# A change to a kernel

A Trainium2 kernel in Tile. Each change is traced through the code before it is run; then its result is given, and at the end why.

## The inputs

From the reference program:

~~~python
D_MODEL = 1024
BATCH = 1
SEQ = 256
DEPTH = 2
HEAD_DIM = 64
ROPE_THETA = 10000.0
RET_HEADS = 4
RET_DK = 64
RET_DV = 64
RET_CHUNK = 128
SWA_Q_HEADS = 6
SWA_KV_HEADS = 2
SWA_WINDOW = 128
SWA_BLOCK = 128
MLA_HEADS = 6
MLA_Q_RANK = 384
MLA_KV_RANK = 256
MLA_NOPE = 64
MLA_ROPE = 32
MLA_V = 64
MLA_BLOCK = 128
RET_W = RET_HEADS * RET_DV
SWA_W = SWA_Q_HEADS * HEAD_DIM
MLA_W = MLA_HEADS * MLA_V
D_MIX = RET_W + SWA_W + MLA_W
IN_SIZES = (
    RET_HEADS * RET_DK,
    RET_HEADS * RET_DK,
    RET_W,
    RET_W,
    SWA_Q_HEADS * HEAD_DIM,
    SWA_KV_HEADS * HEAD_DIM,
    SWA_KV_HEADS * HEAD_DIM,
    MLA_Q_RANK,
    MLA_KV_RANK,
    MLA_ROPE,
)
IN_COLS = sum(IN_SIZES)
N_EXPERTS = 16
N_GROUPS = 4
EXPERTS_PER_GROUP = N_EXPERTS // N_GROUPS
TOP_K = 2
D_EXPERT = 256
DEEPNORM_ALPHA = (2 * DEPTH) ** 0.25
DEEPNORM_BETA = (8 * DEPTH) ** -0.25
LN_EPS = 1e-5
RMS_EPS = 1e-6
NEG_INF = -1e30
N_HEADS = 8
N_KV_HEADS = 2
GQA_GROUP = N_HEADS // N_KV_HEADS
def setup_inputs(seed=0):
    out = dict(first_inputs(seed))
    for name, value in second_inputs(seed + 1).items():
        if name != "x":
            out[name + "_2"] = value
    return out
def setup_inputs(seed=0):
    import zlib
    import numpy as np
    out = dict(_drawn_inputs(seed))
    spreads = {}
    factors = {'ret_gn_w': 8.0,
     'swa_sinks': 8.0,
     'mla_q_norm_w': 5.607,
     'mla_kv_norm_w': 5.541,
     'b_gate_2': 8.0,
     'attn_sink_2': 23.925}
    for name, (base, spread) in spreads.items():
        noise = np.random.default_rng([zlib.crc32(name.encode()), seed]).standard_normal(out[name].shape)
        drawn = base * np.exp(spread * noise) if base else spread * noise
        out[name] = __import__('jax').numpy.asarray(drawn.astype(out[name].dtype))
    for name, factor in factors.items():
        out[name] = (out[name] * factor).astype(out[name].dtype)
    return out
~~~

## The kernel

This version passes the check below. Parts that the changes do not touch are left out, as marked.

~~~python
import math
from collections import namedtuple
from contextlib import ExitStack
import numpy as np
import concourse.bass as bass
import concourse.tile as tile
from concourse import mybir
from concourse._compat import with_exitstack
F32 = mybir.dt.float32
F32R = mybir.dt.float32r
BF16 = mybir.dt.bfloat16
I32 = mybir.dt.int32
AF = mybir.ActivationFunctionType
ALU = mybir.AluOpType
PSUM = bass.MemoryType.PSUM
P = 128
T = 256
D = 1024
KT = 8
NL = 2
NE = 16
DFF = 2816
NF = DFF // P
ALPHA = float((2 * NL) ** 0.25)
LN_EPS = 1e-5
RMS_EPS = 1e-6
NEG = -1e30
RAW = 2048
PIECE = 1024
GATES_AHEAD = 4
TAIL = 3
WARM = (24, 12, 60, 20)
LAG = 2
AFFINE_AT = (5, 7, 9, 11)
SCORES_AHEAD = 1
POOL_STEPS = ((0, 1, 2, 3, 4, 5, 19, 21, 27, 29, 31), (0, 2, 4, 5, 6, 7), (0, 1, 2, 3, 4, 5), (0, 1, 2, 3, 4, 5), (0, 1, 2, 3, 4, 5))
PHASE = {"cq": 0, "gu": 1, "f1w1": 2, "qk2": 3, "f2w1": 4}
SWA_PERM = [0, 3, 1, 4, 2, 5]
GQA_PERM = [0, 4, 1, 5, 2, 6, 3, 7]
ROT_ORDER = [*range(8), *range(16, 40), *range(8, 16), *range(40, 64)]
OUT_ORDER = [5, 6, 7, 0, 1, 2, 3, 4]
def recipe():
    segs = []
    def wide(name, l, kts, n):
        for kt in kts:
            segs.append((name, l, kt * P, 0, n))
    def blocks(name, l, nkt, bs):
        for b in bs:
            for kt in range(nkt):
                segs.append((name, l, kt * P, b * P, P))
    for l in range(NL):
        if l == 0:
            for kt in range(0, 8, 2):
                wide("cq", l, range(kt, kt + 2), 384)
                segs.append(None)
        else:
            wide("cq", l, range(8), 384)
        wide("ckv", l, range(8), 288)
# ... lines 59 to 65 left out
        wide("wo", l, OUT_ORDER, D)
        segs.append(None)
        for e in range(NE):
            wide("gu", l * NE + e, range(8), 512)
            wide("dn", l * NE + e, range(2), D)
            segs.append(None)
    def ffn(i, l):
        for f in range(NF):
            blocks(f"f{i}w1", l, 8, [f])
            blocks(f"f{i}w3", l, 8, [f])
            wide(f"f{i}w2", l, [f], D)
# ... lines 77 to 80 left out
        for kt in range(8):
# ... lines 82 to 96 left out
    tiles = []
    cur, piece, width = [], [], 0
    def close_piece():
        nonlocal piece
        if piece:
            cur.append(piece)
            piece = []
    def close_tile():
        nonlocal cur, width
        close_piece()
        if cur:
            tiles.append(cur)
        cur, width = [], 0
# ... lines 110 to 169 left out
    tiles, total = layout()
# ... lines 171 to 179 left out
COLS = {}
# ... lines 181 to 188 left out
NCOLS = _n
REPS = {}
# ... lines 191 to 197 left out
NREPS = _n
ROWS = ["ln1_g", "ln1_b", "ln2_g", "ln2_b"]
# ... lines 200 to 219 left out
def constants():
# ... lines 221 to 234 left out
    def tables(period, half, inv):
        cs = np.ones((P, T), f)
        sn = np.zeros((P, T), f)
        ang = (pos[:, None] * inv[None, :]).astype(f)
        for m in range(P):
            d = m % period % half
            if d < len(inv):
                cs[m] = np.cos(ang[:, d])
                sn[m] = np.sin(ang[:, d]) * (-1.0 if m % period < half else 1.0)
        return [cs, sn]
# ... lines 245 to 262 left out
    c["cb1"] = np.concatenate(
        [kpe] + tables(64, 32, inv64) + [np.tile(g(ang32).T, (8, 1)) for g in (np.cos, np.sin)]
        + [zero, tri, upper, tri, dec.reshape(P, 4 * 384)],
        axis=1,
# ... lines 267 to 278 left out
        axis=1,
# ... lines 280 to 282 left out
class Weights:
    def __init__(self, nc, raw, pieces, flat):
        self.nc, self.raw, self.pieces, self.flat = nc, raw, pieces, flat
        self.tiles = layout()[0]
        self.loaded = []
        self.phase, self.step = 0, 0
        self.segs = self._run()
    def fill(self):
        off, w, t = self.tiles.pop(0)
        r = self.raw.tile([P, RAW], F32, name="raw", tag="raw")
        self.nc.sync.dma_start(out=r[:, :w], in_=self.flat[off : off + w * P].rearrange("(p c) -> p c", p=P))
        self.loaded.append((r, t))
    def _run(self):
        nc = self.nc
        while self.tiles or self.loaded:
# ... lines 298 to 301 left out
            for p in t:
# ... lines 303 to 308 left out
                hi = self.pieces.tile([P, PIECE], F32R, name="whi", tag="whi")
                lo = self.pieces.tile([P, PIECE], F32R, name="wlo", tag="wlo")
# ... lines 311 to 322 left out
    def pool_steps(self):
        return () if self.phase is None else POOL_STEPS[self.phase]
    def next(self, name):
        s, hi, lo = next(self.segs)
        assert s[0] == name, (s, name)
        return hi, lo
@with_exitstack
def build(ctx: ExitStack, tc: tile.TileContext, ap, tap=None, parts=("b1", "b2")):
    nc = tc.nc
    V, S, G, TE = nc.vector, nc.scalar, nc.gpsimd, nc.tensor
    tap = tap or (lambda name, t: None)
    cst = ctx.enter_context(tc.tile_pool(name="cst", bufs=1))
    rawp = ctx.enter_context(tc.tile_pool(name="rawp", bufs=6))
    piecep = ctx.enter_context(tc.tile_pool(name="piecep", bufs=5))
    t16 = ctx.enter_context(tc.tile_pool(name="t16", bufs=2))
    tok = ctx.enter_context(tc.tile_pool(name="tok", bufs=2))
    tiny = ctx.enter_context(tc.tile_pool(name="tiny", bufs=2))
    ps = ctx.enter_context(tc.tile_pool(name="ps", bufs=2, space=PSUM))
    def bank(tag, name):
        return ps.tile([P, 512], F32, name=name, tag=tag, bufs={"acc": 4, "mm": 2, "tr": 2}[tag])
    cperm = cst.tile([P, ap["cperm"].shape[1]], F32, name="cperm")
    cols = cst.tile([P, NCOLS], F32, name="cols")
    reps = cst.tile([P, NREPS], F32, name="reps")
    rw = cst.tile([P, KT, NE], F32, name="rw")
# ... lines 347 to 349 left out
    keyw = cperm[:, 924:928]
    cntw = cst.tile([P, 268], BF16, name="cntw")
    rb5 = cst.tile([P, NE], F32, name="rb5")
    zeros = cst.tile([P, 256], BF16, name="zeros")
    G.memset(zeros, 0.0)
    def col(name, l, j=None):
        o, w = COLS[name, l]
        return cols[:, o : o + w] if j is None else cols[:, o + j : o + j + 1]
    def rep(name, l):
        o, w = REPS[name, l]
        return reps[:, o : o + w]
    W = Weights(nc, rawp, piecep, ap["wflat"])
    def junk():
        return tiny.tile([P, 512], BF16, name="junk", tag="junk", bufs=1)
    def mm(out, lhsT, rhs, start, stop):
        return TE.matmul(out, lhsT=lhsT, rhs=rhs, start=start, stop=stop)
    def mm3(out, a, b, start, stop):
        mm(out, a[0], b[0], start, False)
        mm(out, a[0], b[1], False, False)
        mm(out, a[1], b[0], False, stop)
    def keep_clock(n):
        o = bank("mm", "idle")
        for _ in range(n):
            mm(o[:, :256], zeros[:, :P], zeros, True, True)
    def gemm_wide(name, x, nk, outs, order=None, nseg=1, tail=1):
        groups = [[i] for i in range(nk - tail)] + [list(range(nk - tail, nk))]
        for group in groups:
            ws = [[W.next(name) for s in range(nseg)] for i in group]
            for t in range(2):
                for i, w in zip(group, ws):
                    kt = order[i] if order else i
                    xa = tuple(h[:, kt, t * P : (t + 1) * P] for h in x[:2])
                    for s in range(nseg):
                        for o, c0, c1 in outs[t][s::nseg]:
                            mm3(o, xa, (w[s][0][:, c0:c1], w[s][1][:, c0:c1]), i == 0, i == nk - 1)
    def gemm_block(name, x, nk, out):
        for kt in range(nk):
            w = W.next(name)
            mm3(out, w, tuple(h[:, kt, :] for h in x[:2]), kt == 0, kt == nk - 1)
    def gemm_halves(name, x, nk, out):
        for kt in range(nk):
            hi, lo = W.next(name)
            mm(out, hi, x.both[:, :, kt, :], kt == 0, False)
            mm(out[:, :T], lo, x.high[:, kt, :], False, kt == nk - 1)
    def rsqrt_n(x, r, n, factor):
        i = tiny.tile([P, n], I32, name="rvi", tag="rv_i", bufs=2)
        y = tiny.tile([P, n], F32, name="rvy", tag="rv_y", bufs=2)
        a = tiny.tile([P, n], F32, name="rva", tag="rv_a", bufs=2)
        b = tiny.tile([P, n], F32, name="rvb", tag="rv_b", bufs=2)
        c1 = 0.703952253
        k = 1.0 / (c1 * c1)
        V.tensor_single_scalar(out=i, in_=x.bitcast(I32), scalar=1, op=ALU.arith_shift_right)
        V.tensor_scalar(out=y.bitcast(I32), in0=i, scalar1=-1.0, scalar2=float(0x5F1FFFF9), op0=ALU.mult, op1=ALU.add)
        V.tensor_tensor(out=a, in0=y, in1=y, op=ALU.mult)
        V.tensor_tensor(out=a, in0=a, in1=x, op=ALU.mult)
        V.scalar_tensor_tensor(out=b, in0=a, scalar=-2.38924456, in1=y, op0=ALU.add, op1=ALU.mult)
        V.tensor_tensor(out=a, in0=b, in1=b, op=ALU.mult)
        V.tensor_tensor(out=a, in0=a, in1=x, op=ALU.mult)
        V.scalar_tensor_tensor(out=y, in0=a, scalar=-k * 10.0 / 3.0, in1=a, op0=ALU.add, op1=ALU.mult)
        V.scalar_tensor_tensor(out=y, in0=y, scalar=5.0 * k * k, in1=b, op0=ALU.add, op1=ALU.mult)
        V.tensor_scalar(out=r, in0=y, scalar1=-c1 * 0.375 / (k * k) * factor, scalar2=None, op0=ALU.mult)
    def rsqrt(x, name, factor=1.0):
        i = tiny.tile([P, 1], I32, name=name + "i", tag="rs_i", bufs=4)
        y = tiny.tile([P, 1], F32, name=name + "y", tag="rs_y", bufs=4)
        a = tiny.tile([P, 1], F32, name=name + "a", tag="rs_a", bufs=4)
        y1 = tiny.tile([P, 1], F32, name=name + "y1", tag="rs_y1", bufs=4)
        r = tiny.tile([P, 1], F32, name=name + "r", tag="rs_r", bufs=8)
        V.tensor_single_scalar(out=i, in_=x.bitcast(I32), scalar=1, op=ALU.arith_shift_right)
        V.tensor_scalar(out=y.bitcast(I32), in0=i, scalar1=-1.0, scalar2=float(0x5F1FFFF9), op0=ALU.mult, op1=ALU.add)
        c1 = 0.703952253
        k = 1.0 / (c1 * c1)
        V.scalar_tensor_tensor(out=a, in0=y, scalar=x, in1=y, op0=ALU.mult, op1=ALU.mult)
        V.scalar_tensor_tensor(out=y1, in0=a, scalar=-2.38924456, in1=y, op0=ALU.add, op1=ALU.mult)
        V.scalar_tensor_tensor(out=a, in0=y1, scalar=x, in1=y1, op0=ALU.mult, op1=ALU.mult)
        V.scalar_tensor_tensor(out=y, in0=a, scalar=-k * 10.0 / 3.0, in1=a, op0=ALU.add, op1=ALU.mult)
        V.scalar_tensor_tensor(out=a, in0=y, scalar=5.0 * k * k, in1=y1, op0=ALU.add, op1=ALU.mult)
        V.tensor_scalar(out=r, in0=a, scalar1=-c1 * 0.375 / (k * k) * factor, scalar2=None, op0=ALU.mult)
        return r
    def split_evac(hi, lo, src, scale=None):
        if scale is None:
            S.copy(hi, src)
            V.tensor_tensor(out=lo, in0=src, in1=hi.bitcast(F32), op=ALU.subtract)
        else:
            S.activation(out=hi, in_=src, func=AF.Copy, scale=scale)
            V.scalar_tensor_tensor(
                out=lo, in0=src, scalar=scale, in1=hi.bitcast(F32), op0=ALU.mult, op1=ALU.subtract
            )
    def new_hl(name):
        t = t16.tile([P, 2, KT, T], F32R, name=name, tag="t16")
        return Split(t[:, 0], t[:, 1], t)
    def transpose_scaled(xn, hl, gain):
        hi, lo = hl.high, hl.low
        for k2 in range(KT // 2):
            tr = bank("tr", "trx")
            for j in range(2):
                kt = 2 * k2 + j
                for t in range(2):
                    TE.transpose(tr[:, j * T + t * P : j * T + (t + 1) * P], xn[:, t, kt * P : (kt + 1) * P], ident)
            for j in range(2):
                kt = 2 * k2 + j
                split_evac(hi[:, kt, :], lo[:, kt, :], tr[:, j * T : (j + 1) * T], gain[:, kt : kt + 1])
    def rms_T(h, gain, name, work, hl=None):
        if hl is None:
            hl = new_hl("xT_" + name)
            transpose_scaled(h, hl, gain)
        rs = [rms_scale(h, t, name) for t in range(2)]
        o = bank("tr", "rrow")
        for t in range(2):
            dg = work.tile([P, P], F32, name="dg", tag="dg", bufs=2)
            V.tensor_scalar(out=dg, in0=ident, scalar1=rs[t], scalar2=None, op0=ALU.mult)
            mm(o[:, t * P : (t + 1) * P], ones, dg, True, True)
        row = work.tile([P, T], F32, name="row", tag="row", bufs=2)
        S.copy(row, o[:, :T])
        return hl, rs, row
    def rms_scale(h, t, name):
        ss = tiny.tile([P, 2], F32, name="ss_" + name, tag="ss")
        for n in range(2):
            S.activation(out=junk(), in_=h[:, t, n * 512 : (n + 1) * 512], func=AF.Square, accum_out=ss[:, n : n + 1])
        m = tiny.tile([P, 1], F32, name="ms_" + name, tag="ms")
        V.tensor_scalar(out=m, in0=ss[:, 0:1], scalar1=ss[:, 1:2], scalar2=D * RMS_EPS, op0=ALU.add, op1=ALU.add)
        return rsqrt(m, name + str(t), D**0.5)
    def ln_stats(r, t, name):
        st = tiny.tile([P, 2, 6], F32, name="st_" + name, tag="bnst")
        mv = tiny.tile([P, 2], F32, name="mv_" + name, tag="bnmv")
        for n in range(2):
            V.bn_stats(out=st[:, n, :], in_=r[:, t, n * 512 : (n + 1) * 512])
        V.bn_aggr(out=mv, in_=st)
        ve = tiny.tile([P, 1], F32, name="ve_" + name, tag="bnve")
        V.tensor_scalar(out=ve, in0=mv[:, 1:2], scalar1=LN_EPS, scalar2=None, op0=ALU.add)
        return mv[:, 0:1], rsqrt(ve, name + str(t))
    def ln_hat(r, name):
        xh = tok.tile([P, 2, D], F32, name="xh_" + name, tag="tok")
        for t in range(2):
            mu, rs = ln_stats(r, t, name)
            nb = tiny.tile([P, 1], F32, name="nb_" + name, tag="bnnb")
            V.scalar_tensor_tensor(out=nb, in0=mu, scalar=-1.0, in1=rs, op0=ALU.mult, op1=ALU.mult)
            S.activation(out=xh[:, t, :512], in_=r[:, t, :512], func=AF.Identity, scale=rs, bias=nb)
            V.tensor_scalar(
                out=xh[:, t, 512:], in0=r[:, t, 512:], scalar1=mu, scalar2=rs, op0=ALU.subtract, op1=ALU.mult
            )
        return xh
    def affine_T(xh, hl, g, b, work):
        hi, lo = hl.high, hl.low
        for k2 in range(KT // 2):
            tr = bank("tr", "trx")
            for j in range(2):
                kt = 2 * k2 + j
                for t in range(2):
                    TE.transpose(tr[:, j * T + t * P : j * T + (t + 1) * P], xh[:, t, kt * P : (kt + 1) * P], ident)
            for j in range(2):
                kt = 2 * k2 + j
                affine_evac(hi[:, kt, :], lo[:, kt, :], tr[:, j * T : (j + 1) * T], g[:, kt : kt + 1], b[:, kt : kt + 1], work)
    def affine_evac(hi, lo, src, g, b, work):
        n = src.shape[-1]
        tmp = work.tile([P, n], F32, name="aff", tag=f"aff{n}", bufs=2)
        S.activation(out=hi, in_=src, func=AF.Identity, scale=g, bias=b)
        V.tensor_scalar(out=tmp, in0=src, scalar1=g, scalar2=b, op0=ALU.mult, op1=ALU.add)
        V.tensor_tensor(out=lo, in0=tmp, in1=hi.bitcast(F32), op=ALU.subtract)
    def softmax_head(work, sc, width, masks, scales, nsink, sink, name):
        tot = sum(width)
        pr = work.tile([P, tot], F32, name="pr_" + name, tag="pr", bufs=2)
        nm = work.tile([P, 2], F32, name="nm_" + name, tag="nm", bufs=4)
        den = work.tile([P, 2], F32, name="den_" + name, tag="den", bufs=4)
        rec = work.tile([P, 2], F32, name="rec_" + name, tag="rec", bufs=4)
        o = 0
        for t in range(2):
            c = slice(o, o + width[t])
            V.tensor_tensor_reduce(
                out=pr[:, c], in0=sc[:, c], in1=masks[t], scale=scales[t], scalar=nsink if nsink is not None else 3e38,
                op0=ALU.add, op1=ALU.min, accum_out=nm[:, t : t + 1],
            )
            S.activation(
# ... lines 522 to 524 left out
        if sink is not None:
            es = work.tile([P, 2], F32, name="es_" + name, tag="es", bufs=4)
            S.activation(out=es, in_=nm, func=AF.Exp, bias=sink, scale=1.0)
            V.tensor_tensor(out=den, in0=den, in1=es, op=ALU.add)
        V.reciprocal(out=rec, in_=den)
# ... lines 530 to 535 left out
    def copy_to(turn, out, src):
        return V.tensor_copy(out, src) if turn else S.copy(out, src)
    def swap_halves(src, dst):
        for p in range(0, P, 32):
            S.dma_start(out=dst[p : p + 32], in_=src[p ^ 32 : (p ^ 32) + 32])
    def rope(src, swapped, dst, cosT, sinT):
        shape = [P, src.shape[1], T]
        G.tensor_tensor(out=dst, in0=src, in1=cosT.unsqueeze(1).to_broadcast(shape), op=ALU.mult)
        V.tensor_tensor(out=swapped, in0=swapped, in1=sinT.unsqueeze(1).to_broadcast(shape), op=ALU.mult)
        return V.tensor_tensor(out=dst, in0=dst, in1=swapped, op=ALU.add)
    def attention1(l, x, hl, work, cb):
# ... lines 547 to 552 left out
        nsink = work.tile([P, 6], F32, name="nsink")
        V.tensor_scalar(out=nsink, in0=rep("sink1", l), scalar1=-1.0, scalar2=None, op0=ALU.mult)
        cq = work.tile([P, 2, 384], F32, name="cq", tag="cq")
        ckv = work.tile([P, 2, 288], F32, name="ckv", tag="ckv")
        kp4 = work.tile([P, 2, 128], F32, name="kp4")
        nrq = work.tile([P, 2], F32, name="nrq")
        oq = [bank("acc", f"oq{t}") for t in range(2)]
        gemm_wide("cq", hl, 8, [[(oq[t][:, :384], 0, 384)] for t in range(2)])
        ssq = work.tile([P, 2], F32, name="ssq")
# ... lines 562 to 567 left out
        sskv = work.tile([P, 2], F32, name="sskv")
        for t in range(2):
            S.activation(out=junk()[:, :256], in_=okv[t][:, :256], func=AF.Square, accum_out=sskv[:, t : t + 1])
            m = tiny.tile([P, 1], F32, name="mkv", tag="ms")
# ... lines 572 to 575 left out
        for t in range(2):
            m = tiny.tile([P, 1], F32, name="mq", tag="ms")
# ... lines 578 to 580 left out
        kr1 = work.tile([P, 2, 32], F32, name="kr1")
        kr2 = work.tile([P, 2, 32], F32, name="kr2")
        kr = ckv[:, :, 256:288]
        V.tensor_tensor(out=kr1, in0=kr, in1=kpe_t[:, :, 0, :], op=ALU.mult)
        V.tensor_tensor(out=kr2[:, :, 0:16], in0=kr[:, :, 16:32], in1=kpe_t[:, :, 1, 0:16], op=ALU.mult)
        V.tensor_tensor(out=kr2[:, :, 16:32], in0=kr[:, :, 0:16], in1=kpe_t[:, :, 1, 16:32], op=ALU.mult)
# ... lines 587 to 592 left out
        ct = work.tile([P, 2, 5, T], F32R, name="ct", tag="ct")
        cth, ctl = ct[:, 0], ct[:, 1]
        mq = work.tile([P, 6, T], F32, name="mq")
        mk = work.tile([P, 6, T], F32, name="mk")
# ... lines 597 to 607 left out
        rq8 = tok.tile([P, 8, T], F32, name="rq8", tag="tok")
# ... lines 609 to 616 left out
        vv = work.tile([P, 2, 384], F32, name="vv")
# ... lines 618 to 626 left out
        qr = work.tile([P, 2, T], F32, name="qr", tag="qr")
# ... lines 628 to 630 left out
        for b in range(2):
            t1 = work.tile([P, T], F32, name="rp1", tag="rp1", bufs=2)
# ... lines 633 to 648 left out
        mv = work.tile([P, 2, 384], F32, name="mv")
# ... lines 650 to 654 left out
        def attend(name, score, vals, masks, scales, sinks, nsinks, first):
            def scores(h):
                sc = bank("mm", "sc")
                score(h, sc)
                return sc
            sc = scores(0)
            for b in range(3):
                out = bank("tr", "po")
                for j in range(2):
# ... lines 664 to 670 left out
                    ptS = work.tile([P, 384], F32, name="ptS", tag="ptS", bufs=2)
# ... lines 672 to 676 left out
        def score(h, sc):
            mm(sc[:, 0:P], mq[:, h, :P], mk[:, h, :P], True, True)
            mm(sc[:, P : P + T], mq[:, h, P:], mk[:, h, :], True, True)
# ... lines 680 to 686 left out
        sqk = work.tile([P, 4, T], F32, name="sqk", tag="ct")
# ... lines 688 to 696 left out
        gg = work.tile([P, 2, 256], F32, name="gg", tag="cq")
        for t in range(2):
            th = work.tile([P, 256], F32, name="th", tag="rp1", bufs=2)
# ... lines 700 to 705 left out
        for h in range(4):
# ... lines 707 to 711 left out
            sT = work.tile([P, 384], F32, name="sT", tag="ptS", bufs=2)
# ... lines 713 to 718 left out
        ro = work.tile([P, 2, 256], F32, name="ro", tag="ckv")
        cen = work.tile([P, 2, 4, 64], F32, name="cen", tag="qr")
        mu = work.tile([P, 2, 4], F32, name="mu")
        va = work.tile([P, 2, 4], F32, name="va")
        rsg = work.tile([P, 2, 4], F32, name="rsg")
        for t in range(2):
            o3 = oret[t][:, :256].rearrange("p (h d) -> p h d", h=4)
            sq = work.tile([P, 4, 64], F32, name="sq", tag="pr", bufs=2)
# ... lines 727 to 731 left out
        V.tensor_scalar(out=va, in0=va, scalar1=1.0 / 64, scalar2=LN_EPS, op0=ALU.mult, op1=ALU.add)
# ... lines 733 to 742 left out
        def score(h, sc):
            r, b = slice(h % 2 * 64, h % 2 * 64 + 64), h // 2
            mm(sc[:, 0:P], sqk[r, b, :P], sqk[r, 3, :P], True, True)
            mm(sc[:, P : P + T], sqk[r, b, P:], sqk[r, 3, :], True, True)
# ... lines 747 to 755 left out
        def residual(t):
            for n in range(2):
                c = slice(n * 512, (n + 1) * 512)
                V.scalar_tensor_tensor(out=x[:, t, c], in0=x[:, t, c], scalar=ALPHA, in1=oo[t][n], op0=ALU.mult, op1=ALU.add)
            return x
        return residual, router
    def router_weights(l, work):
        gw = tiny.tile([P, KT, NE], F32, name="gw", tag="gw", bufs=1)
        bw = work.tile([P, 384], F32, name="bw", tag="pr", bufs=2)[:, :P].rearrange("p (k e) -> p k e", k=KT)
        bs = tiny.tile([P, 2, NE], F32, name="bs", tag="bs", bufs=1)
        sums = tiny.tile([P, 2, NE], F32, name="bsum", tag="bsum", bufs=1)
        G.tensor_tensor(out=gw, in0=rw, in1=col("ln1_g", l).unsqueeze(2).to_broadcast([P, KT, NE]), op=ALU.mult)
        G.tensor_tensor(out=bw, in0=rw, in1=col("ln1_b", l).unsqueeze(2).to_broadcast([P, KT, NE]), op=ALU.mult)
        V.tensor_reduce(out=bs[:, 0], in_=gw.rearrange("p k e -> p e k"), axis=mybir.AxisListType.X, op=ALU.add)
        V.tensor_reduce(out=bs[:, 1], in_=bw.rearrange("p k e -> p e k"), axis=mybir.AxisListType.X, op=ALU.add)
        o = bank("tr", "rws")
        mm(o[:, : 2 * NE], ones, bs.rearrange("p a e -> p (a e)"), True, True)
        V.tensor_scalar(out=sums[:, 0], in0=o[:, :NE], scalar1=1.0 / D, scalar2=None, op0=ALU.mult)
        V.tensor_copy(sums[:, 1], o[:, NE : 2 * NE])
        G.tensor_tensor(out=gw, in0=gw, in1=sums[:, 0:1].to_broadcast([P, KT, NE]), op=ALU.subtract)
        return gw, sums[:, 1]
    def route(rT, stats, router, work):
        gw, bs = router
        lg = bank("mm", "lg")
        lgs = work.tile([P, 2, NE], F32, name="lgs")
# ... lines 781 to 790 left out
        def w(shape, name):
            return work.tile([P] + shape, F32, name=name)
        TT, TS = V.tensor_tensor, V.tensor_scalar
        sc = w([2, 4, 4], "rsc")
        bi = w([2, 4, 4], "rbi")
        S.activation(out=sc.rearrange("p t g e -> p (t g e)"), in_=lgs.rearrange("p t e -> p (t e)"), func=AF.Tanh, scale=0.5)
# ... lines 797 to 806 left out
        V.tensor_reduce(out=gs.rearrange("p t g -> p (t g)"), in_=pr, axis=mybir.AxisListType.X, op=ALU.max)
        mx = w([2], "rmx")
        V.tensor_reduce(out=mx, in_=gs, axis=mybir.AxisListType.X, op=ALU.max)
        G1 = w([2, 4], "rG")
        Gb = work.tile([P, 2, 4], BF16, name="rGb")
# ... lines 812 to 814 left out
        V.tensor_reduce(out=mx, in_=gs, axis=mybir.AxisListType.X, op=ALU.max)
# ... lines 816 to 827 left out
        tot = w([4], "rtot")
        rk4 = w([2, 4], "rrk4")
        slot = w([2], "rslot")
        flat = lambda a: a.rearrange("p t g -> p (t g)")
        TT(out=flat(rk4), in0=flat(G1), in1=cn[:, :8], op=ALU.mult)
        V.tensor_reduce(out=slot, in_=rk4, axis=mybir.AxisListType.X, op=ALU.add)
        V.tensor_copy(tot, cn[:, 8:12])
        def gates():
            TS(out=sc, in0=sc, scalar1=0.5, scalar2=0.5, op0=ALU.mult, op1=ALU.add)
            pk = w([2, 4, 4], "rpk")
# ... lines 838 to 855 left out
            dn = w([2], "rdn")
            V.tensor_reduce(out=dn, in_=vs, axis=mybir.AxisListType.X, op=ALU.add)
            V.reciprocal(out=dn, in_=dn)
            TT(out=vs, in0=vs, in1=dn.unsqueeze(2).to_broadcast([P, 2, 4]), op=ALU.mult)
            return vs
        return G1, slot, tot, gates
    def moe(l, residual, router):
        with ExitStack() as es:
            work = es.enter_context(tc.tile_pool(name="moe", bufs=1))
            gb = work.tile([P, 2, D], F32, name="gb1")
            base = (4 * l) * D
            for j in range(2):
                nc.sync.dma_start(
                    out=gb[:, j, :], in_=ap["rows"][base + j * D : base + (j + 1) * D].partition_broadcast(P)
                )
            rT = work.tile([P, 2, KT, P], F32, name="rT", tag="m8")
            stats = []
            xs = [work.tile([P, 2, D], F32R, name=f"xs{t}", tag="hl8", bufs=2) for t in range(2)]
            def centre(t):
                mu, rs = stats[t]
                nb = tiny.tile([P, 1], F32, name="nb_ln1", tag="bnnb")
                V.scalar_tensor_tensor(out=nb, in0=mu, scalar=-1.0, in1=rs, op0=ALU.mult, op1=ALU.mult)
                for n in range(2):
                    c = slice(n * 512, (n + 1) * 512)
                    S.activation(out=r[:, t, c], in_=r[:, t, c], func=AF.Identity, scale=rs, bias=nb)
                    S.copy(xs[t][:, 0, c], r[:, t, c])
                    split = G.tensor_tensor(
                        out=xs[t][:, 1, c], in0=r[:, t, c], in1=xs[t][:, 0, c].bitcast(F32), op=ALU.subtract
                    )
                return split
            for t in range(2):
                r = residual(t)
                stats.append(ln_stats(r, t, "ln1"))
                for k4 in range(2):
                    tr = bank("acc", "trx")
                    for j in range(4):
                        kt = 4 * k4 + j
                        TE.transpose(tr[:, j * P : (j + 1) * P], r[:, t, kt * P : (kt + 1) * P], ident)
                    with tc.high_priority(offset=200):
                        S.copy(rT[:, t, 4 * k4 : 4 * k4 + 4, :].rearrange("p k s -> p (k s)"), tr)
                if t == 0:
                    centre(0)
            G1, slot, tot, late = route(rT, stats, router, work)
            split = centre(1)
            tap(f"G{l}", G1)
            pm = work.tile([P, 2, 4, P], F32R, name="pm")
            for t in range(2):
                routed = V.tensor_scalar(
                    out=pm[:, t].rearrange("p g s -> p (g s)"), in0=iota, scalar1=slot[:, t : t + 1],
                    scalar2=None, op0=ALU.is_equal,
                )
            xgh = t16.tile([P, KT, 512], F32R, name="xgh", tag="t16")
            xgl = t16.tile([P, KT, 512], F32R, name="xgl", tag="t16")
            o0 = bank("tr", "ogu")
            for kt in range(KT + LAG):
                if kt < KT:
                    c = slice(kt * P, (kt + 1) * P)
                    o = bank("mm" if kt % 3 == 2 else "acc", "og")
                    for q in range(2):
                        for t in range(2):
                            mm(o, xs[t][:, q, c], pm[:, t].rearrange("p g s -> p (g s)"), t + q == 0, t + q == 2)
                    affine_evac(
                        xgh[:, kt, :], xgl[:, kt, :], o, col("ln1_g", l, kt), col("ln1_b", l, kt), work
                    )
                if kt >= LAG:
                    i = kt - LAG
                    with tc.issue_after(split.ins):
                        w = W.next("gu")
                    mm3(o0, (xgh[:, i, :P], xgl[:, i, :P]), w, i == 0, i == KT - 1)
            gates = late()
            tap(f"gates{l}", gates)
            def gate_up(e, half=None):
                g = e // 4
                o = bank("tr", "ogu")
                for kt in range(KT):
                    c = slice(g * P, (g + 1) * P)
                    w = W.next("gu")
                    mm3(o, (xgh[:, kt, c], xgl[:, kt, c]), w, kt == 0, kt == KT - 1)
                    if kt == 3 and half:
                        half()
                return o
            mi = work.tile([P, 2], I32, name="mi")
            mf = work.tile([P, 4], F32, name="mf")
            m1 = work.tile([P, 2], F32, name="m1")
# ... lines 940 to 944 left out
            V.tensor_reduce(out=m1[:, 0:1], in_=tot, axis=mybir.AxisListType.X, op=ALU.max)
            V.tensor_scalar(out=mf, in0=tot, scalar1=128.5, scalar2=None, op0=ALU.is_gt)
            V.tensor_tensor(out=mf, in0=mf, in1=keyw, op=ALU.mult)
            V.tensor_reduce(out=m1[:, 1:2], in_=mf, axis=mybir.AxisListType.X, op=ALU.add)
            V.tensor_scalar(out=m1[:, 1:2], in0=m1[:, 1:2], scalar1=-4.0, scalar2=16.0, op0=ALU.mult, op1=ALU.add)
            V.tensor_scalar(out=m1[:, 1:2], in0=m1[:, 1:2], scalar1=12.0, scalar2=None, op0=ALU.min)
            V.tensor_copy(mi, m1)
            most = nc.values_load(mi[0:1, 0:1], min_val=0, max_val=T)
            group = nc.values_load(mi[0:1, 1:2], engines=[mybir.EngineType.SP], min_val=0, max_val=12)
            with tc.If(most > P):
                overflow(l, xs, gates, G1, slot, acc, group, work)
            gp = bank("mm", "gp")
            for g in range(4):
                for t in range(2):
                    mm(gp[:, g * 4 : (g + 1) * 4], pm[:, t, g, :].bitcast(F32), gates[:, t, :], t == 0, t == 1)
            gsl = work.tile([P, 16], F32, name="gsl")
            V.tensor_copy(gsl, gp[:, :16])
            pT = work.tile([P, 4, T], F32R, name="pT")
# ... lines 963 to 971 left out
            def down(e, hh, w):
                nonlocal ya
                g, j = e // 4, e % 4
                for f in range(2):
                    for n in range(2):
                        c = slice(n * 512, (n + 1) * 512)
                        a = tuple(x[:, f * P : (f + 1) * P] for x in hh)
                        mm3(ya[n], a, (w[f][0][:, c], w[f][1][:, c]), j == 0 and f == 0, j == 3 and f == 1)
                if j == 3:
                    y = work.tile([P, 2, D], F32R, name="ysp", tag="hl8", bufs=2)
                    for n in range(2):
                        c = slice(n * 512, (n + 1) * 512)
                        split_evac(y[:, 0, c], y[:, 1, c], ya[n])
                    for t in range(2):
                        for n in range(2):
                            c = slice(n * 512, (n + 1) * 512)
                            mm(acc[t][n], pT[:, g, t * P : (t + 1) * P], y[:, 0, c], False, False)
                            mm(acc[t][n], pT[:, g, t * P : (t + 1) * P], y[:, 1, c], False, g == 3)
            def turn(o, a):
                for f in range(2):
                    TE.transpose(o[:, f * P : (f + 1) * P], a[:, f * P : (f + 1) * P], ident)
                hh = work.tile([P, 2, 256], F32R, name="hh", tag="hh", bufs=2)
                split_evac(hh[:, 0, :], hh[:, 1, :], o[:, :256])
                return hh[:, 0, :], hh[:, 1, :]
            def finish(e, o, wd):
                sl = work.tile([P, 256], F32, name="sl", tag="sl", bufs=2)
                a = work.tile([P, 256], F32, name="a", tag="a", bufs=2)
                S.activation(out=sl, in_=o[:, :256], func=AF.Silu)
                V.scalar_tensor_tensor(
                    out=a, in0=o[:, 256:], scalar=gsl[:, e : e + 1], in1=sl, op0=ALU.mult, op1=ALU.mult
                )
                return e, (o, a), wd
            pend = finish(0, o0, [W.next("dn") for _ in range(2)])
            for e in range(1, NE + 1):
                hh = []
                if e < NE:
                    o = gate_up(e, lambda: hh.extend(turn(*pend[1])))
                    wd = [W.next("dn") for _ in range(2)]
                else:
                    hh.extend(turn(*pend[1]))
                if pend[0] % 4 == 0:
# ... lines 1013 to 1016 left out
                if e in AFFINE_AT:
                    t, j = divmod(AFFINE_AT.index(e), 2)
                    op = ALU.add if j else ALU.mult
                    with tc.issue_after(W.on_pool.ins):
                        G.tensor_tensor(out=r[:, t, :], in0=r[:, t, :], in1=gb[:, j, :], op=op)
            keep_clock(WARM[2])
            r2 = tok.tile([P, 2, D], F32, name="r2", tag="tok")
            for t in range(2):
                for n in range(2):
                    c = slice(n * 512, (n + 1) * 512)
                    V.scalar_tensor_tensor(
                        out=r2[:, t, c], in0=r[:, t, c], scalar=ALPHA, in1=acc[t][n], op0=ALU.mult, op1=ALU.add
                    )
            tap(f"r2_{l}", r2)
        return r2
    def overflow(l, xs, gates, G1, slot, acc, first, work):
        with tc.tile_pool(name="ovf", bufs=1) as ov:
            rk = ov.tile([P, 2], F32, name="rk")
            gi = ov.tile([P, 2, 4], F32, name="gi")
            for t in range(2):
                V.tensor_tensor(out=gi[:, t], in0=G1[:, t], in1=iota[:, ::P], op=ALU.mult)
            V.tensor_reduce(out=rk, in_=gi, axis=mybir.AxisListType.X, op=ALU.add)
            V.tensor_tensor(out=rk, in0=slot, in1=rk, op=ALU.subtract)
            V.tensor_scalar(out=rk, in0=rk, scalar1=-128.0, scalar2=None, op0=ALU.add)
            pm = ov.tile([P, 2, P], F32R, name="opm")
            for t in range(2):
                V.tensor_scalar(out=pm[:, t, :], in0=iota[:, :P], scalar1=rk[:, t : t + 1], scalar2=None, op0=ALU.is_equal)
            xy = work.tile([P, 2, D], F32, name="oxy", tag="m8")
            x, y = xy[:, 0].rearrange("p (k s) -> p k s", k=KT), xy[:, 1]
            for kt in range(KT):
                o = bank("mm", "oog")
                c = slice(kt * P, (kt + 1) * P)
                for t in range(2):
                    mm(o[:, :P], xs[t][:, 0, c], pm[:, t, :], t == 0, False)
                    mm(o[:, :P], xs[t][:, 1, c], pm[:, t, :], False, t == 1)
                S.activation(
                    out=x[:, kt, :], in_=o[:, :P], func=AF.Identity, scale=col("ln1_g", l, kt), bias=col("ln1_b", l, kt)
                )
            gp = bank("mm", "ogp")
            for t in range(2):
                mm(gp[:, :4], pm[:, t, :].bitcast(F32), gates[:, t, :], t == 0, t == 1)
            gs = ov.tile([P, 4], F32, name="ogs")
            V.tensor_copy(gs, gp[:, :4])
            pT = ov.tile([P, 2, P], F32, name="opT")
# ... lines 1061 to 1066 left out
            for j in range(4):
                def load(c0):
                    q0, c = P * (c0 // RAW * RAW), c0 % RAW
                    n = min(RAW, 6144 - c0 // RAW * RAW)
                    part = view[bass.ds(first + j, 1), q0 : q0 + P * n].rearrange("a (p c) -> p (a c)", p=P)
                    w = ov.tile([P, 512], F32, name="ow", tag="ow", bufs=1)
                    nc.sync.dma_start(out=w, in_=part[:, c : c + 512])
                    return w
# ... lines 1075 to 1077 left out
                sl = ov.tile([P, 256], F32, name="osl", tag="osl")
# ... lines 1079 to 1083 left out
                aT = ov.tile([P, 256], F32, name="oaT", tag="oaT")
# ... lines 1085 to 1098 left out
    def ffn(i, h, l, work, hl=None):
        hl, rs, row = rms_T(h, col(f"f{i}n", l), f"f{i}", work, hl)
        acc = [[bank("acc", f"f{t}{n}") for n in range(2)] for t in range(2)]
        pend = None
        def down(*steps):
            for t in range(2):
                for f, hh, w in steps:
                    a = tuple(x[:, t * P : (t + 1) * P] for x in hh)
                    for n in range(2):
                        c = slice(n * 512, (n + 1) * 512)
                        mm3(acc[t][n], a, (w[0][:, c], w[1][:, c]), f == 0, f == NF - 1)
        for f in range(NF):
# ... lines 1111 to 1117 left out
            sl = work.tile([P, T], F32, name="fsl", tag="rp1", bufs=2)
            hp = work.tile([P, T], F32, name="fhp", tag="w1k", bufs=2)
            vl = work.tile([P, T], F32, name="fvl", tag="rp1", bufs=2)
            hh = work.tile([P, 2, T], F32R, name="fhh", tag="w2k", bufs=2)
# ... lines 1122 to 1133 left out
        hn = tok.tile([P, 2, D], F32, name=f"h{i}", tag="tok")
        for t in range(2):
            hr = tiny.tile([P, 1], F32, name="hr", tag="hr")
# ... lines 1137 to 1141 left out
    def mixer(h, l, work, cb):
        cos16, sin16 = cb[:, 0:256], cb[:, 256:512]
        m0, m1 = cb[:, 512:768], cb[:, 768:1024]
        pool = cb[:, 1024:2112].rearrange("p (s w t) -> p s w t", s=2, w=4)
        hl, rs, row = rms_T(h, col("mixn", l), "mx", work)
        nsink = work.tile([P, 8], F32, name="nsink2")
        V.tensor_scalar(out=nsink, in0=rep("sink2", l), scalar1=-1.0, scalar2=None, op0=ALU.mult)
        hb = work.tile([P, 16], F32, name="hb")
        V.tensor_scalar(out=hb, in0=col("bgate", l), scalar1=0.5, scalar2=None, op0=ALU.mult)
        pw = work.tile([P, 4, P], F32, name="pw")
        S.dma_start(out=pw, in_=ap["poolw"][:, l])
        nsc = work.tile([P, 2], F32, name="nsc")
        for t in range(2):
            V.tensor_scalar(out=nsc[:, t : t + 1], in0=rs[t], scalar1=-0.125, scalar2=None, op0=ALU.mult)
        q = work.tile([P, 5, T], F32, name="q2", tag="pTm")
        qr = work.tile([P, 5, T], F32, name="q2r")
# ... lines 1158 to 1164 left out
        swapped = work.tile([P, 5, T], F32, name="q2s", tag="vp")
# ... lines 1166 to 1178 left out
        vp = work.tile([P, 2, 640], F32, name="vp", tag="vp")
# ... lines 1180 to 1184 left out
        aT = work.tile([P, 2, 4, T], F32R, name="aT", tag="aT")
        def scores(i):
            b, j = divmod(i, 2)
            sc = bank("acc", "sc2")
            for t in range(2):
                o, c = sc[:, t * T : (t + 1) * T], slice(t * P, (t + 1) * P)
                mm(o, qs[j][:, b, c], ks[:, j], True, False)
                mm(o, qs[j][half[j], b, c], kl[half[j]], False, True)
            return sc
        sc = [scores(i) for i in range(SCORES_AHEAD)]
        for b in range(4):
            out = bank("tr", "po2")
            for j in range(2):
# ... lines 1198 to 1209 left out
                ptS = work.tile([P, 512], F32, name="ptS2", tag="w2k", bufs=2)
# ... lines 1211 to 1215 left out
        pT = work.tile([P, 2, 4, T], F32R, name="pTm", tag="pTm")
        for g in range(4):
# ... lines 1218 to 1222 left out
            pl = work.tile([P, T], F32, name="pl", tag="w1k", bufs=2)
# ... lines 1224 to 1227 left out
        def gate(m):
            o = bank("mm", "ogt")
            gemm_block("ga", hl, 8, o[:, :T])
            gemm_block("gb", hl, 8, o[:, T:])
            gt = work.tile([P, 512], F32, name="gt", tag="gt", bufs=GATES_AHEAD)
            V.tensor_tensor(
                out=gt.rearrange("p (b t) -> p b t", b=2), in0=row.unsqueeze(1).to_broadcast([P, 2, T]),
                in1=o.rearrange("p (b t) -> p b t", b=2), op=ALU.mult,
            )
            S.activation(out=gt[:, :T], in_=gt[:, :T], func=AF.Tanh, scale=0.5, bias=hb[:, m : m + 1])
            S.activation(out=gt[:, T:], in_=gt[:, T:], func=AF.Tanh, scale=0.5, bias=hb[:, 8 + m : 9 + m])
            gts[m] = gt
        def branch(m):
            o = bank("mm", "obr")
            gemm_block("bra", (aT[:, 0], aT[:, 1]), 4, o[:, :T])
            gemm_block("brp", (pT[:, 0], pT[:, 1]), 4, o[:, T:])
            mg = work.tile([P, 512], F32, name="mg", tag="w2k", bufs=2)
            V.scalar_tensor_tensor(out=mg, in0=gts.pop(m), scalar=1.0, in1=o, op0=ALU.add, op1=ALU.mult)
            ms = work.tile([P, T], F32, name="msum", tag="w1k", bufs=2)
            G.tensor_tensor(out=ms, in0=mg[:, :T], in1=mg[:, T:], op=ALU.add)
            split_evac(ml[0][:, m, :], ml[1][:, m, :], ms, 0.5)
# ... lines 1249 to 1257 left out
        hn = tok.tile([P, 2, D], F32, name="hmx", tag="tok")
# ... lines 1259 to 1263 left out
    xT = tok.tile([P, KT, T], F32, name="x0T", tag="tok")
# ... lines 1265 to 1276 left out
    V.tensor_scalar(out=rb5, in0=rep("rbias", 0), scalar1=0.5, scalar2=None, op0=ALU.add)
    x = tok.tile([P, 2, D], F32, name="x0", tag="tok")
    for l in range(NL):
        with tc.tile_pool(name="at1", bufs=1) as work:
            cb = work.tile([P, ap["cb1"].shape[1]], F32, name="cb1")
            residual, router = attention1(l, x, hl, work, cb)
        r2 = moe(l, residual, router)
        xh = ln_hat(r2, "ln2")
        with tc.tile_pool(name="ln2w", bufs=1) as work:
            gf = work.tile([P, 2, KT], F32, name="gf")
# ... lines 1287 to 1293 left out
            gb = work.tile([P, 2, D], F32, name="gb2")
# ... lines 1295 to 1297 left out
            x = tok.tile([P, 2, D], F32, name="x2", tag="tok")
            for t in range(2):
                E = V if l + 1 == NL and t else G
# ... lines 1301 to 1304 left out
    with tc.tile_pool(name="b2", bufs=1) as work:
        cb = work.tile([P, ap["cb2"].shape[1]], F32, name="cb2")
        S.dma_start(out=cb, in_=ap["cb2"])
# ... lines 1308 to 1314 left out
        fg = work.tile([P, D], F32, name="fg", tag="aT")
        S.dma_start(out=fg, in_=ap["rows"][4 * NL * D : (4 * NL + 1) * D].partition_broadcast(P))
        y = tok.tile([P, 2, D], F32, name="y", tag="tok")
# ... lines 1318 to 1346 left out
def kernel(**inputs):
# ... lines 1348 to 1351 left out
    for name, v in host_arrays(inputs).items():
        arrays[f"in_{name}_dram"] = v
        ap[name] = nc.dram_tensor(f"in_{name}_dram", v.shape, mybir.dt.from_np(v.dtype), kind="ExternalInput").ap()
    ap["out"] = nc.dram_tensor("out_0_dram", (T, D), F32, kind="ExternalOutput").ap()
# ... lines 1356 to 1360 left out
~~~

## The check

Each version is built for the chip and then run in the instruction-level simulator with its race detector on. The run must end, and the outputs must be finite and agree with the reference within bounds. A version can fail by a data race, a semaphore race, a deadlock, NaN or inf, wrong values, a read of memory that it has not written, or a refusal by the build. The simulator fills memory that was never written with NaN and refuses most reads of bytes that still belong to an earlier tile. Tile gives a tile its slot at its first write; tiles of one tag take their slots in the order in which the code first writes them, while other ready work may be reordered; a deadlock over slots is found when the kernel is built.

## Change 1, to the kernel above

~~~diff
--- before.py
+++ after.py
@@ -31,7 +31,8 @@
 TAIL = 3
 WARM = (24, 12, 60, 20)
 LAG = 2
-AFFINE_AT = (5, 7, 9, 11)
+SEED_AT = 1
+AFFINE_AT = (1, 3, 5, 7)
 SCORES_AHEAD = 1
 POOL_STEPS = ((0, 1, 2, 3, 4, 5, 19, 21, 27, 29, 31), (0, 2, 4, 5, 6, 7), (0, 1, 2, 3, 4, 5), (0, 1, 2, 3, 4, 5), (0, 1, 2, 3, 4, 5))
 PHASE = {"cq": 0, "gu": 1, "f1w1": 2, "qk2": 3, "f2w1": 4}
@@ -468,24 +469,24 @@
         m = tiny.tile([P, 1], F32, name="ms_" + name, tag="ms")
         V.tensor_scalar(out=m, in0=ss[:, 0:1], scalar1=ss[:, 1:2], scalar2=D * RMS_EPS, op0=ALU.add, op1=ALU.add)
         return rsqrt(m, name + str(t), D**0.5)
-    def ln_stats(r, t, name):
+    def ln_stats(r, name):
         st = tiny.tile([P, 2, 6], F32, name="st_" + name, tag="bnst")
         mv = tiny.tile([P, 2], F32, name="mv_" + name, tag="bnmv")
         for n in range(2):
-            V.bn_stats(out=st[:, n, :], in_=r[:, t, n * 512 : (n + 1) * 512])
+            V.bn_stats(out=st[:, n, :], in_=r[n])
         V.bn_aggr(out=mv, in_=st)
         ve = tiny.tile([P, 1], F32, name="ve_" + name, tag="bnve")
         V.tensor_scalar(out=ve, in0=mv[:, 1:2], scalar1=LN_EPS, scalar2=None, op0=ALU.add)
-        return mv[:, 0:1], rsqrt(ve, name + str(t))
+        return mv[:, 0:1], rsqrt(ve, name)
     def ln_hat(r, name):
         xh = tok.tile([P, 2, D], F32, name="xh_" + name, tag="tok")
         for t in range(2):
-            mu, rs = ln_stats(r, t, name)
+            mu, rs = ln_stats(r[t], name + str(t))
             nb = tiny.tile([P, 1], F32, name="nb_" + name, tag="bnnb")
             V.scalar_tensor_tensor(out=nb, in0=mu, scalar=-1.0, in1=rs, op0=ALU.mult, op1=ALU.mult)
-            S.activation(out=xh[:, t, :512], in_=r[:, t, :512], func=AF.Identity, scale=rs, bias=nb)
+            S.activation(out=xh[:, t, :512], in_=r[t][0], func=AF.Identity, scale=rs, bias=nb)
             V.tensor_scalar(
-                out=xh[:, t, 512:], in0=r[:, t, 512:], scalar1=mu, scalar2=rs, op0=ALU.subtract, op1=ALU.mult
+                out=xh[:, t, 512:], in0=r[t][1], scalar1=mu, scalar2=rs, op0=ALU.subtract, op1=ALU.mult
             )
         return xh
     def affine_T(xh, hl, g, b, work):
@@ -885,7 +886,7 @@
                 return split
             for t in range(2):
                 r = residual(t)
-                stats.append(ln_stats(r, t, "ln1"))
+                stats.append(ln_stats([r[:, t, n * 512 : (n + 1) * 512] for n in range(2)], f"ln1{t}"))
                 for k4 in range(2):
                     tr = bank("acc", "trx")
                     for j in range(4):
@@ -917,6 +918,11 @@
                     affine_evac(
                         xgh[:, kt, :], xgl[:, kt, :], o, col("ln1_g", l, kt), col("ln1_b", l, kt), work
                     )
+                if kt in AFFINE_AT:
+                    t, j = divmod(AFFINE_AT.index(kt), 2)
+                    op = ALU.add if j else ALU.mult
+                    with tc.issue_after(W.on_pool.ins):
+                        G.tensor_tensor(out=r[:, t, :], in0=r[:, t, :], in1=gb[:, j, :], op=op)
                 if kt >= LAG:
                     i = kt - LAG
                     with tc.issue_after(split.ins):
@@ -934,25 +940,11 @@
                     if kt == 3 and half:
                         half()
                 return o
-            mi = work.tile([P, 2], I32, name="mi")
-            mf = work.tile([P, 4], F32, name="mf")
-            m1 = work.tile([P, 2], F32, name="m1")
             acc = [[bank("acc", f"ya{t}{n}") for n in range(2)] for t in range(2)]
             for t in range(2):
                 for n in range(2):
                     for c in range(0, 512, 256):
                         mm(acc[t][n][:, c : c + 256], zeros[:, :P], zeros, c == 0, False)
-            V.tensor_reduce(out=m1[:, 0:1], in_=tot, axis=mybir.AxisListType.X, op=ALU.max)
-            V.tensor_scalar(out=mf, in0=tot, scalar1=128.5, scalar2=None, op0=ALU.is_gt)
-            V.tensor_tensor(out=mf, in0=mf, in1=keyw, op=ALU.mult)
-            V.tensor_reduce(out=m1[:, 1:2], in_=mf, axis=mybir.AxisListType.X, op=ALU.add)
-            V.tensor_scalar(out=m1[:, 1:2], in0=m1[:, 1:2], scalar1=-4.0, scalar2=16.0, op0=ALU.mult, op1=ALU.add)
-            V.tensor_scalar(out=m1[:, 1:2], in0=m1[:, 1:2], scalar1=12.0, scalar2=None, op0=ALU.min)
-            V.tensor_copy(mi, m1)
-            most = nc.values_load(mi[0:1, 0:1], min_val=0, max_val=T)
-            group = nc.values_load(mi[0:1, 1:2], engines=[mybir.EngineType.SP], min_val=0, max_val=12)
-            with tc.If(most > P):
-                overflow(l, xs, gates, G1, slot, acc, group, work)
             gp = bank("mm", "gp")
             for g in range(4):
                 for t in range(2):
@@ -987,6 +979,24 @@
                             c = slice(n * 512, (n + 1) * 512)
                             mm(acc[t][n], pT[:, g, t * P : (t + 1) * P], y[:, 0, c], False, False)
                             mm(acc[t][n], pT[:, g, t * P : (t + 1) * P], y[:, 1, c], False, g == 3)
+            def other_windows():
+                mi = work.tile([P, 2], I32, name="mi")
+                mf = work.tile([P, 4], F32, name="mf")
+                m1 = work.tile([P, 2], F32, name="m1")
+                V.tensor_reduce(out=m1[:, 0:1], in_=tot, axis=mybir.AxisListType.X, op=ALU.max)
+                V.tensor_scalar(out=mf, in0=tot, scalar1=128.5, scalar2=None, op0=ALU.is_gt)
+                V.tensor_tensor(out=mf, in0=mf, in1=keyw, op=ALU.mult)
+                V.tensor_reduce(out=m1[:, 1:2], in_=mf, axis=mybir.AxisListType.X, op=ALU.add)
+                V.tensor_scalar(out=m1[:, 1:2], in0=m1[:, 1:2], scalar1=-4.0, scalar2=16.0, op0=ALU.mult, op1=ALU.add)
+                V.tensor_scalar(out=m1[:, 1:2], in0=m1[:, 1:2], scalar1=12.0, scalar2=None, op0=ALU.min)
+                V.tensor_copy(mi, m1)
+                most = nc.values_load(mi[0:1, 0:1], min_val=0, max_val=T)
+                group = nc.values_load(mi[0:1, 1:2], engines=[mybir.EngineType.SP], min_val=0, max_val=12)
+                with tc.If(most > P):
+                    overflow(l, xs, gates, G1, slot, acc, group, work)
+            def seed(t):
+                for n in range(2):
+                    S.activation(out=acc[t][n], in_=r[:, t, n * 512 : (n + 1) * 512], func=AF.Copy, scale=ALPHA)
             def turn(o, a):
                 for f in range(2):
                     TE.transpose(o[:, f * P : (f + 1) * P], a[:, f * P : (f + 1) * P], ident)
@@ -1009,26 +1019,17 @@
                     wd = [W.next("dn") for _ in range(2)]
                 else:
                     hh.extend(turn(*pend[1]))
+                if e == SEED_AT:
+                    seed(0)
+                    seed(1)
+                    other_windows()
                 if pend[0] % 4 == 0:
                     ya = [bank("mm", f"yg{n}") for n in range(2)]
                 down(pend[0], hh, pend[2])
                 if e < NE:
                     pend = finish(e, o, wd)
-                if e in AFFINE_AT:
-                    t, j = divmod(AFFINE_AT.index(e), 2)
-                    op = ALU.add if j else ALU.mult
-                    with tc.issue_after(W.on_pool.ins):
-                        G.tensor_tensor(out=r[:, t, :], in0=r[:, t, :], in1=gb[:, j, :], op=op)
             keep_clock(WARM[2])
-            r2 = tok.tile([P, 2, D], F32, name="r2", tag="tok")
-            for t in range(2):
-                for n in range(2):
-                    c = slice(n * 512, (n + 1) * 512)
-                    V.scalar_tensor_tensor(
-                        out=r2[:, t, c], in0=r[:, t, c], scalar=ALPHA, in1=acc[t][n], op0=ALU.mult, op1=ALU.add
-                    )
-            tap(f"r2_{l}", r2)
-        return r2
+        return acc
     def overflow(l, xs, gates, G1, slot, acc, first, work):
         with tc.tile_pool(name="ovf", bufs=1) as ov:
             rk = ov.tile([P, 2], F32, name="rk")
~~~

### Trace

1. Hunks in order.
 - Constants: `SEED_AT = 1` is new and `AFFINE_AT` becomes `(1, 3, 5, 7)`.
 - `ln_stats(r, name)` and `ln_hat` take lists of 512-column operands. The `bnst`, `bnmv`, `bnve` and `bnnb` tiles keep their tags.
 - The `ln1` call passes two slices of `r[:, t]`.
 - The four Pool affine operations on `r` move into the `kt` loop and read `gb`.
 - The count arithmetic, `values_load` and `tc.If` move into `other_windows()`.
 - `seed(t)` is new: ScalarE writes `ALPHA * r` into the four `acc` banks.
 - The expert loop calls seed, seed, windows at `e == 1`. The late affines and `r2` (tag `tok`) go, and `acc` is returned.

2. Affine schedule. `kt` runs over `range(KT + LAG)`, that is 0 to 9, so all four values are met. At `kt=1`, index 0 gives t=0, j=0, a multiply by `gb[:, 0]`. At 3 it is t=0 add, at 5 t=1 multiply, at 7 t=1 add. Each t gets gain then bias, in trace order on one tile, as before. The names `t`, `j`, `op` are overwritten in the loop. Does a later line use a stale one? The next matmuls open `for q` and `for t` afresh, and `i = kt - LAG` does not use them, so the overwrite is harmless.

3. Does anything still need the unscaled `r`? Its readers are the transposes into `rT`, `S.copy(xs[t][:, 0, c], r[:, t, c])` and the Pool subtract into `xs[t][:, 1, c]`. `centre(0)` is called inside the `for t` loop and `split = centre(1)` after `route`, both before the `kt` loop. Tile records these reads, so the in-place Pool write is a tracked write after read. `overflow` is handed `xs`, not `r`. The remaining reader is `seed`, which wants the affined value.

4. `W.on_pool.ins` at `kt=1`. The first gate-up `W.next` comes at `kt=2`, so at 1 the attribute is from an earlier weight. `on_pool` is set in left-out lines of `_run`. The phase tuple for `cq` includes Pool steps, and attention consumed those weights already, so an earlier Pool instruction should exist. Slot waits apart, an edge to an instruction traced earlier cannot form a cycle. The Pool operation also waits for the `gb` DMA, traced at the head of `moe`, ahead of the fills demanded by later `gu` steps. No trace-order dependency points backwards.

5. Written bits of `acc`. Per bank: `mm(acc[..][:, 0:256], zeros.., True, False)` clears the bits of the 2 KiB bank and sets columns 0 to 255. The second matmul, columns 256 to 511 with start False, finds clear bits, overwrites with zero and sets them. The output has 128 partitions, so all four quadrants are set. All 512 columns then hold zero with bits set.

6. Seed. `S.activation(out=acc[t][n], ..., func=AF.Copy, scale=ALPHA)` writes F32 to PSUM, legal for ScalarE. The Trainium skill's PSUM page warns that ScalarE writes leave the bits alone, and that only a zero seed is safe whichever way the bits stand. Are they certainly set here? The zeroing matmuls precede the write on the same banks in both l=0 and l=1. No start=True matmul targets `acc` between them in the printed lines: gate-up uses `tr`, `gp` uses `mm`, and eight live banks have separate storage. So the following matmuls with start False add onto the seed.

7. Is any contribution placed before the seed and overwritten by it? The accumulation in `down` occurs only for `j == 3`, first for pend 3 at e=4. The overflow contribution is inside `other_windows()`, called after `seed(0)` and `seed(1)`. The zeroing is earlier. Writes of each bank are therefore zero, seed, overflow, groups 0 to 3. Tile's same-bank dependencies order TensorE, ScalarE, TensorE. The matmuls inside the overflow that touch `acc` are left out; they previously added onto the zeroed banks and get the same bits now.

8. PSUM slots at the moved `If`. The banks are acc 4, mm 2, tr 2. Before: acc 4 live, `o0` live in tr, mm free. Now at e=1: acc 4 live; `o0` was finished by `turn` through `split_evac` at `kt == 3` of `gate_up(1)`, while the new `ogu` is live in tr. That is again one of two. In mm, `gp` was copied to `gsl`; `ya` is allocated after the window call. Could `ya` already hold both mm banks? `if pend[0] % 4 == 0` stands below `other_windows()`, so no. The slots available to `overflow` equal those before.

9. SBUF tags at the moved `If`. `oxy` shares `m8` with `rT`, whose readers ended in `route`. `xs` holds both `hl8` slots; `ysp` first claims one at e=4, after the overflow's last read. `tot`, `G1`, `slot` and `gates` have their own tags with one buffer and nothing printed rewrites them. `wd` for expert 0 and expert 1 hold four pieces of each of `whi` and `wlo` out of five, which the loop already held at `down(0)`. The overflow's weights come through its own `ow` tile.

10. Space. `r2` used an existing tag, and `mi`, `mf`, `m1` only move. `ovf` now opens when `pT`, `hh`, `sl`, `a` and `gsl` have been written. Could that raise a peak? Those tags belong to the enclosing `moe` pool in both versions. The `cst` total and how the builder sizes a pool are not visible, so no total can be formed; no new tile is added.

11. `tok` rotation, two slots. Old order in layer 0: x0T, rq8, x, r2, xh, x2. New in layer 0: x0T, rq8, x, xh, x2. `xh` takes the slot of `rq8`, dead since attention. `x2` takes the slot of `r`, last read by `seed(1)`. The next layer's `rq8` takes the slot of `xh`, leaving `x2` in place. No claimant waits on a tile read after it.

12. `ln_hat(acc, "ln2")`. `r[t]` is a list of two [P,512] PSUM tiles in `ps`, which outlives `moe`. `bn_stats` reads one PSUM input of 512 F32 into SBUF. `tensor_scalar` reads bank `acc[t][1]` with SBUF scalars, one PSUM tensor input, legal on VectorE. ScalarE reads `acc[t][0]` at the same time, a different bank, after `rs` which follows both `bn_stats`. Next `acc` requests come in the next layer or in block 2, after these reads in trace order. The last matmul in each bank (g=3) precedes the reads by dependency, and `keep_clock` writes mm banks.

13. Values: `ALPHA*r + sum` in F32 either way, only the order of rounding changes. All 256 tokens and 1024 columns are covered by t and n over 2. Whether a left-out line still names `r2` in the outer loop's old shape cannot be seen; the printed caller passes it only to `ln_hat`.

14. Weighing. No certain fault was found. The riskiest new access is the nonzero ScalarE seed under later start=False matmuls; it is closed by `mm(acc[t][n][:, c : c + 256], zeros[:, :P], zeros, c == 0, False)`, which leaves every bit set before the seed. Next is the moved `If`, closed by the equal slot counts and by the seed preceding it. The forecast is a pass, with unseen pool sizing and overflow lines as the residual risk.

Verdict before the run: it passes the check (chance of passing: 84 in 100).

### Result

The version passed the check.

## Why change 1 passed

A near version deadlocked:

~~~text
DeadlockException: Deadlock detected!
Tile oog_2191 (needed by I-2176, BassTileConditionalBlock from kernel.py::990) is waiting for a slot of tag 'mm' of pool 'ps' (bufs=2); all of that tag's slots are held by yg0_1905, yg1_1906.
Tile ysp_2462 (needed by I-2463, InstTensorCopy from kernel.py::431) is waiting for a slot of tag 'hl8' of pool 'moe' (bufs=2); all of that tag's slots are held by xs0_1466, xs1_1467.
Tile whi_2613 (needed by I-2615, InstTensorCopy from kernel.py::312) is waiting for a slot of tag 'whi' (without tag= or offset=, a tile's tag is its name) of pool 'piecep' (bufs=5); all of that tag's slots are held by whi_2130, whi_2134, whi_2531, whi_2535, whi_2609.
[cut]
~~~

From that version to this one:

~~~diff
--- before.py
+++ after.py
@@ -32,6 +32,6 @@
 WARM = (24, 12, 60, 20)
 LAG = 2
-SEED_AT = 4
-AFFINE_AT = (1, 1, 2, 3)
+SEED_AT = 1
+AFFINE_AT = (1, 3, 5, 7)
 SCORES_AHEAD = 1
 POOL_STEPS = ((0, 1, 2, 3, 4, 5, 19, 21, 27, 29, 31), (0, 2, 4, 5, 6, 7), (0, 1, 2, 3, 4, 5), (0, 1, 2, 3, 4, 5), (0, 1, 2, 3, 4, 5))
@@ -919,4 +919,9 @@
                         xgh[:, kt, :], xgl[:, kt, :], o, col("ln1_g", l, kt), col("ln1_b", l, kt), work
                     )
+                if kt in AFFINE_AT:
+                    t, j = divmod(AFFINE_AT.index(kt), 2)
+                    op = ALU.add if j else ALU.mult
+                    with tc.issue_after(W.on_pool.ins):
+                        G.tensor_tensor(out=r[:, t, :], in0=r[:, t, :], in1=gb[:, j, :], op=op)
                 if kt >= LAG:
                     i = kt - LAG
@@ -1024,9 +1029,4 @@
                 if e < NE:
                     pend = finish(e, o, wd)
-                if e in AFFINE_AT:
-                    t, j = divmod(AFFINE_AT.index(e), 2)
-                    op = ALU.add if j else ALU.mult
-                    with tc.issue_after(W.on_pool.ins):
-                        G.tensor_tensor(out=r[:, t, :], in0=r[:, t, :], in1=gb[:, j, :], op=op)
             keep_clock(WARM[2])
         return acc
~~~

The easiest place to break is the point in the expert loop where the conditional `overflow` runs. It requests `mm` banks (`oog` and `ogp` among them), so both slots of that tag must be free or become free without it, and it still reads `xs0` and `xs1`, which fill both `hl8` slots.

In the near version `SEED_AT = 4`. `ya = [bank("mm", f"yg{n}") ...]` was claimed at e=1, for pend 0, and is read only at `j == 3`, in the `down` call that follows `other_windows()` at e=4. The message closes the ring: `oog` waits for `yg0`, `yg1`. Their release needs `split_evac(y[:, 0, c], ...)`, whose tile `ysp` waits for `xs0`, `xs1`, and `overflow` reads those. The full `whi` tag is likely a consequence.

With `SEED_AT = 1`, `other_windows()` stands above `if pend[0] % 4 == 0`, so no `yg` bank exists yet and `gp` is already copied to `gsl`. `ysp` comes first at e=4, after the block. The seed must follow the affines, so they move into the `kt` loop at `(1, 3, 5, 7)`, before the expert loop.

The rule, from the message and the code: a block must not request a slot whose holder is released only by work that waits for that block.

On a chip. No chip run of this version is shown, and a pass in the simulator leaves that open.

The trace in hindsight. Steps 8 and 9 decided it: step 8 asked whether `ya` could already hold both `mm` banks, and step 9 placed the first `ysp` at e=4, after the last read of `xs`. Together they exclude the near version's ring. Step 3's list of readers leaves out `bn_stats` and the in-place activation in `centre`, both also traced before the `kt` loop. Step 4 rested on the left-out `_run` for `on_pool`; step 7 on unseen `acc` matmuls in `overflow`; step 13 on the left-out caller lines. The pass settles the doubts of steps 4 and 13, and step 10's space question, for the build and simulator. Whether the simulated inputs enter the `If` is not shown, so the values added by the unseen `acc` matmuls of step 7 stay open. Steps 5 and 6 close the nonzero seed by the code and the skill's written-bits rule, since the zeroing matmuls set every column's bit.

To carry over. When a conditional block moves within a software-pipelined loop, list for each tag it requests who holds the slots at that trip, and check that no holder's release needs a tile waiting on something the block still reads.
